# A change to a kernel

A Trainium2 kernel in Tile. Each change is traced through the code before it is run; then its result is given, and at the end why.

## The inputs

From the reference program:

~~~python
D_MODEL = 2048
BATCH = 1
SEQ = 1024
DEPTH = 1
ATT_HEAD_DIM = D_MODEL // 16
ATT_HEADS = 8
ATT_KV_HEADS = 2
ATT_WIDTH = ATT_HEADS * ATT_HEAD_DIM
ATT_KV_WIDTH = ATT_KV_HEADS * ATT_HEAD_DIM
WINDOW = 128
ATT_BLOCK = 128
ROPE_THETA = 10000.0
M_HEADS = 4
M_V_DIM = D_MODEL // 8
M_QK_DIM = M_V_DIM // 2
M_WIDTH = M_HEADS * M_V_DIM
M_QK_WIDTH = M_HEADS * M_QK_DIM
M_CHUNK = 64
MIX_WIDTH = ATT_WIDTH + M_WIDTH
IN_SIZES = (ATT_WIDTH, ATT_KV_WIDTH, ATT_KV_WIDTH, M_QK_WIDTH, M_QK_WIDTH, M_WIDTH, M_WIDTH, 4 * M_HEADS)
IN_WIDTH = ATT_WIDTH + 2 * ATT_KV_WIDTH + 2 * M_QK_WIDTH + 2 * M_WIDTH + 4 * M_HEADS
N_EXPERTS = 16
EXPERT_FF = D_MODEL // 2
CAPACITY_FACTOR = 2
EPS = 1e-6
kernel_name = "hymba_style_swa_mlstm_ec_moe_encoder"
_drawn_inputs = setup_inputs
def setup_inputs(seed: int = 0) -> dict:
    key = jax.random.key(seed)
    ks = jax.random.split(key, 16)
    f32 = jnp.float32
    nrm = lambda k, shape, scale: jax.random.normal(k, shape, f32) * scale
    f_bias = jnp.linspace(3.0, 6.0, M_HEADS, dtype=f32)
    gate_noise = nrm(ks[5], (DEPTH, 4, M_HEADS), 0.1)
    b_gates = gate_noise + jnp.stack([jnp.zeros((M_HEADS,), f32), jnp.zeros((M_HEADS,), f32), f_bias, f_bias])[None]
    return {
        "x": nrm(ks[0], (BATCH, SEQ, D_MODEL), 1.0),
        "c": nrm(ks[1], (BATCH, D_MODEL), 1.0),
        "w_ada": nrm(ks[2], (DEPTH, D_MODEL, 6 * D_MODEL), 0.5 * D_MODEL ** -0.5),
        "b_ada": nrm(ks[3], (DEPTH, 6 * D_MODEL), 0.01),
        "w_in": nrm(ks[4], (DEPTH, D_MODEL, IN_WIDTH), D_MODEL ** -0.5),
        "b_gates": b_gates,
        "q_gain": 1.0 + nrm(ks[6], (DEPTH, ATT_HEAD_DIM), 0.1),
        "k_gain": 1.0 + nrm(ks[7], (DEPTH, ATT_HEAD_DIM), 0.1),
        "sink": nrm(ks[8], (DEPTH, ATT_HEADS), 1.0),
        "m_gain": 1.0 + nrm(ks[9], (DEPTH, M_WIDTH), 0.1),
        "w_out": nrm(ks[10], (DEPTH, MIX_WIDTH, D_MODEL), MIX_WIDTH ** -0.5),
        "w_router": nrm(ks[11], (DEPTH, D_MODEL, N_EXPERTS), D_MODEL ** -0.5),
        "w_gate": nrm(ks[12], (DEPTH, N_EXPERTS, D_MODEL, EXPERT_FF), D_MODEL ** -0.5),
        "w_up": nrm(ks[13], (DEPTH, N_EXPERTS, D_MODEL, EXPERT_FF), D_MODEL ** -0.5),
        "w_down": nrm(ks[14], (DEPTH, N_EXPERTS, EXPERT_FF, D_MODEL), EXPERT_FF ** -0.5),
    }
def setup_inputs(seed=0):
    import zlib
    import numpy as np
    out = dict(_drawn_inputs(seed))
    spreads = {}
    factors = {'b_ada': 5.603, 'q_gain': 8.0, 'k_gain': 8.0, 'sink': 8.0, 'm_gain': 4.556}
    for name, (base, spread) in spreads.items():
        noise = np.random.default_rng([zlib.crc32(name.encode()), seed]).standard_normal(out[name].shape)
        drawn = base * np.exp(spread * noise) if base else spread * noise
        out[name] = __import__('jax').numpy.asarray(drawn.astype(out[name].dtype))
    for name, factor in factors.items():
        out[name] = (out[name] * factor).astype(out[name].dtype)
    return out
~~~

## The kernel

This version passes the check below. Parts that the changes do not touch are left out, as marked.

~~~python
import math
from contextlib import ExitStack, nullcontext
import numpy as np
import concourse.bass as bass
import concourse.tile as tile
from concourse import mybir
from concourse._compat import with_exitstack
F32 = mybir.dt.float32
F32R = mybir.dt.float32r
BF = mybir.dt.bfloat16
I32 = mybir.dt.int32
AF = mybir.ActivationFunctionType
OP = mybir.AluOpType
AX = mybir.AxisListType
PSUM = bass.MemoryType.PSUM
D = 2048
S = 1024
DH = 128
KT = D // 128
NT = S // 128
IN_W = 4624
AQ, AK, AV, MQ, MK, MV, MO, MG = 0, 1024, 1280, 1536, 2048, 2560, 3584, 4608
EPS = 1e-6
QSCALE = DH ** -0.5
BIG = 1e30
# ... lines 26 to 34 stand in the diff
PACE, PACEQ = 1.75, 0.5
YB = 5
NLO = 3
def _dram(nc, name, shape, dt=F32):
    return nc.dram_tensor(name, shape, dt, kind="Internal").ap()
def view(ap, offset, dims):
    return bass.AP(tensor=ap.tensor, offset=ap.offset + offset, ap=dims)
class Filler:
    def __init__(self):
        self.queue = []
    def add(self, gen):
        self.queue.append(gen)
    def step(self, n=1):
        while n and self.queue:
            try:
                next(self.queue[0])
                n -= 1
            except StopIteration:
                self.queue.pop(0)
    def drain(self):
        while self.queue:
            self.step()
@with_exitstack
def tile_kernel(ctx: ExitStack, tc: tile.TileContext, x, c, w_ada, b_ada, w_in, b_gates, q_gain, k_gain, sink,
                m_gain, w_out, w_router, w_gate, w_up, w_down, cosT, sinT, ident_in, near, after, out,
# ... lines 60 to 82 left out
    consts = ctx.enter_context(tc.tile_pool(name="consts", bufs=1))
# ... lines 84 to 89 left out
    def rsqrt(dst, src, tmp):
        nc.scalar.activation(tmp, src, AF.Ln)
        nc.scalar.activation(dst, tmp, AF.Exp, scale=-0.5)
        nc.vector.tensor_mul(tmp, dst, dst)
        nc.vector.tensor_mul(tmp, tmp, src)
        nc.vector.tensor_scalar(tmp, tmp, -0.5, 1.5, op0=OP.mult, op1=OP.add)
        nc.vector.tensor_mul(dst, dst, tmp)
    def bank(tag="s", pool=None, dt=F32):
        pool = pool or (psA if tag == "acc" else psB)
        return pool.tile([128, 512], dt, name=tag, tag=tag)
    ident = consts.tile([128, 128], F32, name="ident")
    nc.scalar.dma_start(ident, ident_in)
# ... lines 102 to 121 left out
    nc.scalar.activation(ce, craw, AF.Exp, scale=-1.0)
# ... lines 123 to 131 left out
    pt = bank("t")
    nc.tensor.transpose(pt[:, 0:108], rows, ident[0:108, 0:108])
    nc.vector.tensor_copy(cols, pt[:, 0:108])
    nc.vector.tensor_scalar(qg, cols[:, 96:98], QSCALE, None, op0=OP.mult)
    nc.vector.tensor_copy(kg, cols[:, 98:100])
    ada_fill, att_fill = Filler(), Filler()
# ... lines 138 to 142 left out
    def quad(slot, dt=F32R):
        pool = mx if slot < 5 else hpool
        return pool.tile([128, 4, S], dt, name=f"quad{slot}", tag=f"quad{slot}")
# ... lines 146 to 150 left out
    def ada_unit(pool, u, rows_at_once, eng, alu):
        acc = pool.tile([128, 512], F32, name="ada_acc", bufs=2 if pool is ae else 1)
        for j0 in range(0, 16, rows_at_once):
# ... lines 154 to 156 left out
            for j in range(rows_at_once):
                k = j0 + j
                if k == 0:
                    alu.tensor_scalar(acc, t[:, j], csil[:, 0:1], None, op0=OP.mult)
                else:
                    alu.scalar_tensor_tensor(acc, t[:, j], csil[:, k:k + 1], acc, op0=OP.mult, op1=OP.add)
            yield None
        yield acc
    def ada_col(pool, u, dst, bcol, plus, rows_at_once, eng, ps=None, alu=nc.vector):
        acc = None
        for acc in ada_unit(pool, u, rows_at_once, eng, alu):
            if acc is None:
                yield
        ps = bank("t") if ps is None else ps
# ... lines 171 to 174 left out
    def ada_row(pool, u, rows_at_once, eng):
        col = pool.tile([128, 4], F32, name="ada_c", bufs=2)
        yield from ada_col(pool, u, col, b_col[:, 4 * u:4 * u + 4], 0.0, rows_at_once, eng)
        ps = bank("t")
        nc.tensor.transpose(ps[0:4, 0:128], col, ident)
# ... lines 180 to 183 left out
    ae_cm = tc.tile_pool(name="adae", bufs=3, side="right")
    ae = ae_cm.__enter__()
    ps_scale = bank("s")
    with tc.tile_pool(name="xp", bufs=1, side="right") as xp:
        epsc = xp.tile([128, 1], F32, name="epsc")
        nc.vector.memset(epsc, EPS)
        def x_scale(i):
# ... lines 191 to 194 left out
            for q in range(2):
                sq = wp.tile([128, 1024], BF, name="ev", tag="ev", bufs=2)
                nc.scalar.activation(sq, xt[:, q * 1024:(q + 1) * 1024], AF.Square, accum_out=ss[:, q:q + 1])
            nc.vector.tensor_scalar(ss[:, 4:5], ss[:, 0:1], ss[:, 1:2], 1.0 / D, op0=OP.add, op1=OP.mult)
            nc.scalar.activation(ss[:, 2:3], ss[:, 4:5], AF.Ln, bias=epsc)
            nc.vector.tensor_scalar(ss[:, 1:2], ss[:, 4:5], EPS, None, op0=OP.add)
            nc.scalar.activation(ss[:, 2:3], ss[:, 2:3], AF.Exp, scale=-0.5)
            nc.vector.tensor_scalar(ss[:, 3:4], ss[:, 2:3], ss[:, 2:3], ss[:, 1:2], op0=OP.mult, op1=OP.mult)
            nc.vector.tensor_scalar(ss[:, 3:4], ss[:, 3:4], -0.5, 1.5, op0=OP.mult, op1=OP.add)
            nc.vector.tensor_scalar(dg, ident, ss[:, 2:3], ss[:, 3:4], op0=OP.mult, op1=OP.mult)
            return xt, dg
        ahead = [x_scale(i) for i in range(XL)]
        for i in range(NT):
# ... lines 208 to 210 left out
            for q in range(4):
                ps = bank(XB[(4 * i + q) % len(XB)])
# ... lines 213 to 217 left out
                nc.scalar.copy(dst, p3)
# ... lines 219 to 221 left out
    bp_cm = tc.tile_pool(name="bias", bufs=1)
# ... lines 223 to 225 left out
    def gate_prep(pool):
# ... lines 227 to 235 left out
        nc.scalar.activation(gf, gf, AF.Exp, scale=-1.0)
# ... lines 237 to 263 left out
        rt = t64("grt", 16).rearrange("p (a c) -> p a c", a=2)
        for d in range(2):
            nc.sync.dma_start(rt[32 * d:32 * d + 4], view(red_d, 32 * d, [[8, 4], [64, 2], [1, 8]]))
# ... lines 267 to 269 left out
        for i in range(8):
            nc.vector.scalar_tensor_tensor(mp[0:4, i + 1:i + 2], mp[0:4, i:i + 1], rt[0:4, 1, i:i + 1],
                                           rt[0:4, 0, i:i + 1], op0=OP.max, op1=OP.add)
            j = 7 - i
            nc.vector.scalar_tensor_tensor(mp[32:36, j:j + 1], mp[32:36, j + 1:j + 2], rt[32:36, 1, j:j + 1],
                                           rt[32:36, 0, j:j + 1], op0=OP.max, op1=OP.add)
# ... lines 276 to 283 left out
        nc.vector.tensor_scalar(mcol[:, 2:3], mcol[:, 1:2], -1.0, None, op0=OP.mult)
        nc.scalar.activation(mcol[:, 3:4], mcol[:, 0:1], AF.Exp, bias=mcol[:, 2:3])
        nc.sync.dma_start(al_d, mcol[:, 3:4])
        e = t64("gf")
        nc.scalar.activation(e, M, AF.Exp, bias=mcol[:, 0:1], scale=-1.0)
        nc.sync.dma_start(e_d, e)
        nc.vector.tensor_add(b, b, M)
        nc.scalar.activation(b, b, AF.Exp, scale=-1.0)
        es = t64("gi")
        nc.scalar.activation(es, a, AF.Exp, bias=mcol[:, 2:3])
        nc.sync.dma_start(alb, view(al_d, 0, [[0, 128], [1, 64]]))
        yield
        ps = bank("t")
        for i, t in enumerate((a, b, es)):
            nc.tensor.transpose(ps[:, i * 64:(i + 1) * 64], t, ident[0:64, 0:64])
# ... lines 299 to 302 left out
    def split(raw, kt, width, scale, perm=False):
        n = raw.shape[1]
        hi = wp.tile([128, n, width], F32R, name="w_hi", tag="w_hi")
        lo = wp.tile([128, n, width], F32R, name="w_lo", tag="w_lo")
        if scale is None:
            nc.scalar.copy(hi, raw)
            nc.vector.tensor_sub(lo, raw, hi)
            return hi, lo
        for j in range(n):
            k = kt + j
            s = scale[k // 4][:, k % 4:k % 4 + 1]
            r, h, l = raw[:, j, :width], hi[:, j], lo[:, j]
            parts = [(r, h, l)]
            if perm:
                parts = [(paired(r, x, False), paired(h, x, True), paired(l, x, True)) for x in range(2)]
            for r, h, l in parts:
                nc.scalar.mul(h, r, s)
                nc.vector.scalar_tensor_tensor(l, r, s, h, op0=OP.mult, op1=OP.subtract)
        return hi, lo
    def bias_step(accv, raw, kt):
        for j in range(raw.shape[1]):
            s = sh1[:, kt + j:kt + j + 1]
            if kt + j == 0:
                nc.vector.tensor_scalar(accv, raw[:, j], s, None, op0=OP.mult)
            else:
                nc.vector.scalar_tensor_tensor(accv, raw[:, j], s, accv, op0=OP.mult, op1=OP.add)
    def load_w(pool, col0, width, kt, n, name, bufs=None):
        raw = pool.tile([128, n, width], F32, name=name, tag=name, bufs=bufs)
        nc.sync.dma_start(raw, view(w_in, kt * 128 * IN_W + col0, [[IN_W, 128], [128 * IN_W, n], [1, width]]))
        return raw
    def bias_cols(accv, nsub, perm=False):
        if perm:
            acc0, accv = accv, bp.tile([128, 256], F32, name="accq", tag="accq", bufs=1)
            for x in range(2):
                nc.scalar.copy(paired(accv, x, True), paired(acc0, x, False))
        ps = bank("t")
# ... lines 339 to 342 left out
        nc.scalar.copy(col[:, 0:nsub], ps[:, 0:nsub])
        return col
    def mm3(ps, ah, al, bh, bl, start, stop):
        nc.tensor.matmul(ps, ah, bh, start=start, stop=False)
        nc.tensor.matmul(ps, ah, bl, start=False, stop=False)
        return nc.tensor.matmul(ps, al, bh, start=False, stop=stop)
# ... lines 349 to 351 left out
    def block_T(col0, evac, shifted=True, before=None, pace=PACE, perm=False):
# ... lines 353 to 356 left out
        for kk in range(8):
# ... lines 358 to 360 left out
            raw = load_w(wp, col0, 256, kt, 2, "w_raw", bufs=4)
# ... lines 362 to 365 left out
            hi, lo = split(raw, kt, nsub * 128, sc1p, perm)
# ... lines 367 to 380 left out
    def block_N(col0, dst):
        accv = accv_tile(512)
        brow = bp.tile([128, 512], F32, name="brow", tag="brow", bufs=1)
        for th in range(2):
            accs = [bank("acc") for _ in range(4)]
            for kt in range(KT):
                raw = load_w(wp, col0, 512, kt, 1, "w_raw", bufs=4)
                hi, lo = split(raw, kt, 512, sc1p)
# ... lines 389 to 421 left out
    with tc.tile_pool(name="early", bufs=1, side="right") as ep:
# ... lines 423 to 431 left out
        for g in range(4):
            gg, hi = graw[:, :, 4 * g:4 * g + 4], gw[:, :, 32 * g:32 * g + 4]
# ... lines 434 to 444 left out
    ada_fill.drain()
    ae_cm.__exit__(None, None, None)
    def with_shift(col0, width, base, evac, perm=False):
        nsub = max(width // 128, 1)
        accv = accv_tile(width)
        for kk in range(8):
            t = ap.tile([128, 2, 512], F32, name="ada_w")
            raw = t[:, :, 0:width]
# ... lines 453 to 520 left out
        nc.scalar.activation(ps, ps, AF.Identity, bias=col)
# ... lines 522 to 525 left out
        nc.scalar.activation(ps, ps, AF.Identity, bias=col)
# ... lines 527 to 534 left out
    with tc.tile_pool(name="rope", bufs=1, side="right") as rp:
# ... lines 536 to 550 left out
        att_fill.drain()
    at_cm = tc.tile_pool(name="att", bufs=2, side="right")
    at = at_cm.__enter__()
    def attention():
        for g in range(2):
# ... lines 556 to 559 left out
            for n in range(NT):
                lo, hi = max(n - 1, 0), min(n + 2, NT)
# ... lines 562 to 567 left out
                P = []
                for h in range(4):
                    ps = bank("s")
                    nc.tensor.matmul(ps[:, 0:nk], q[:, h], kT[:, lo * 128:hi * 128], start=True, stop=True)
                    p = at.tile([128, 384], F32, name="P", tag="P", bufs=4)
                    nc.vector.tensor_tensor_reduce(p[:, 0:nk], ps[:, 0:nk], maskA[:, m0:m0 + nk], 1.0,
                                                   sinkb[:, 4 * g + h:4 * g + h + 1], op0=OP.add, op1=OP.max,
                                                   accum_out=st[:, 0, h:h + 1])
                    P.append(p)
                    if h % 2:
# ... lines 578 to 581 left out
                        for e in (h - 1, h):
                            nc.scalar.activation(P[e][:, 0:nk], P[e][:, 0:nk], AF.Exp, bias=st[:, 1, e:e + 1],
                                                 accum_out=st[:, 3, e:e + 1])
# ... lines 585 to 609 left out
        def mk_evac(sub, half, ps, col, b=b):
# ... lines 611 to 613 left out
        def mq_evac(sub, half, ps, col, b=b):
# ... lines 615 to 624 left out
    for b in range(4):
        def mo_evac(sub, half, ps, col, b=b):
            o = ev_tile()
            last_sigmoid[0] = nc.scalar.activation(o, ps, AF.Sigmoid, bias=col)
            nc.scalar.dma_start(smo_d[2 * b + sub, :, half * 512:(half + 1) * 512], o)
        block_T(MO + 256 * b, mo_evac)
    att_fill.drain()
    ada_fill.drain()
    with tc.issue_after(last_sigmoid[0].ins):
# ... lines 634 to 641 left out
    work = quad(0, F32)
    g1b = work[:, 0:2].rearrange("p a b -> p (a b)")
    mxh4, mxl4 = zip(*[(quad(a), quad(b)) for a, b in ((1, 3), (2, 4))])
    def mix_tile(k, raw=None):
        whole = raw is None
        if whole:
            raw = work[:, 2 + k % 2]
            nc.sync.dma_start(raw, mix_d[k])
        h, l = (t[k % 8 // 4][:, k % 4] for t in (mxh4, mxl4))
        n = S if whole else 512
        for ts in [slice(i, i + n) for i in range(0, S, n)]:
            nc.scalar.copy(h[:, ts], raw[:, ts])
            nc.vector.tensor_sub(l[:, ts], raw[:, ts], h[:, ts])
        return h, l
    raw_load = [None]
    def out_block(tg, nb, mixes, k0, accs=None, tts=range(4)):
        if k0 == 0 and tg == 1:
            nc.sync.dma_start(g1b[:, nb * 512:(nb + 1) * 512], view(mod_d, nb * 512, [[0, 128], [1, 512]]))
        begin = accs is None
        accs = accs or [bank("acc") for _ in tts]
        for k in range(8):
            raw = wp.tile([128, 1, 512], F32, name="w_raw", tag="w_raw", bufs=4)
            raw_load[0] = nc.sync.dma_start(raw[:, 0], w_out[(k0 + k) * 128:(k0 + k + 1) * 128,
                                                             nb * 512:(nb + 1) * 512])
            nc.gpsimd.tensor_mul(raw[:, 0], raw[:, 0], g1b[:, nb * 512:(nb + 1) * 512])
            hi, lo = split(raw, k, 512, None)
            if mixes[k] is None:
                mixes[k] = mix_tile(k0 + k)
            h, l = mixes[k]
            for acc, tt in zip(accs, tts):
                ts = slice((tg * 4 + tt) * 128, (tg * 4 + tt + 1) * 128)
                mm3(acc, h[:, ts], l[:, ts], hi[:, 0], lo[:, 0], begin and k == 0, k == 7 and k0 + tg + nb > 0)
            yield
        yield accs
    def mlstm(ml):
        msk = ml.tile([128, 2, 128], F32, name="msk", tag="msk", bufs=1)
        nc.sync.dma_start(msk, after)
        for h in range(4):
# ... lines 680 to 697 left out
            for c in range(NT):
                cs = slice(c * 128, (c + 1) * 128)
                if c % 4 == 0:
                    pk = bank("s")
                pks = pk[:, (c % 4) * 128:(c % 4 + 1) * 128]
                nc.tensor.transpose(pks, kT[:, cs], ident)
                for d in range(2):
# ... lines 705 to 707 left out
                    nc.scalar.mul(ke[:, d, cs], pks, gcol[:, 2, r:r + 1])
                if c % 4 == 3:
                    hf = slice((c - 3) * 128, (c + 1) * 128)
                    for d in range(2):
                        nc.scalar.activation(E[:, d, hf], E[:, d, hf], AF.Exp, scale=-1.0)
                        nc.gpsimd.tensor_mul(qe[:, d, hf], qT[:, hf], qe[:, d, hf])
                    yield
            for i in range(NT - 1):
                for d in range(2):
# ... lines 717 to 719 left out
                    pu = bank("s" if d else "t")
# ... lines 721 to 723 left out
                    else:
                        nc.vector.scalar_tensor_tensor(C[:, d, n], C[:, d, c], alb[:, r:r + 1], pu[:, 0:257],
                                                       op0=OP.mult, op1=OP.add)
                yield
            for g in range(2):
                hf = slice(g * 512, (g + 1) * 512)
                pq = bank("s")
# ... lines 731 to 736 left out
            for c in range(NT):
                cs = slice(c * 128, (c + 1) * 128)
                pn = []
                for d in range(2):
                    p = bank("s" if d else "t")
# ... lines 742 to 749 left out
                nc.vector.scalar_tensor_tensor(st[:, 2:4, c], den, -1.0, den, op0=OP.mult, op1=OP.max)
# ... lines 751 to 753 left out
                nc.scalar.mul(t1, pn[0][:, 0:256], st[:, 2, c:c + 1])
                nc.vector.scalar_tensor_tensor(hs[:, c], pn[1][:, 0:256], st[:, 3, c:c + 1], t1,
                                               op0=OP.mult, op1=OP.add)
                nc.scalar.activation(t1, hs[:, c], AF.Square, scale=1.0 / 16.0, accum_out=st[:, 4, c:c + 1])
# ... lines 758 to 761 left out
            for c in range(0, NT, 2):
                pT = bank("t")
                for i in range(2):
                    nc.scalar.mul(hs[:, c + i], hs[:, c + i], st[:, 6, c + i:c + i + 1])
                    for v in range(2):
                        nc.tensor.transpose(pT[:, v * 256 + i * 128:v * 256 + (i + 1) * 128],
                                            hs[:, c + i, v * 128:(v + 1) * 128], ident)
                for v in range(2):
                    o = smo[:, v, c * 128:(c + 2) * 128]
                    nc.vector.scalar_tensor_tensor(o, pT[:, v * 256:(v + 1) * 256],
                                                   cols[:, 100 + 2 * h + v:101 + 2 * h + v], o,
                                                   op0=OP.mult, op1=OP.mult)
# ... lines 774 to 780 left out
    with tc.tile_pool(name="ml", bufs=1, side="right") as ml:
        m_fill = Filler()
        m_fill.add(mlstm(ml))
        for tg, nb in [(1, 0), (1, 1), (1, 2), (1, 3), (0, 1), (0, 2), (0, 3), (0, 0)]:
                accs = None
                for k, accs in enumerate(out_block(tg, nb, mixes, 0)):
                    if accs is None and (tg == 0 or nb or k > 1):
                        m_fill.step(5)
                if tg + nb == 0:
                    held = accs
                    break
                for tt in range(4):
                    o = ev_tile()
                    r = (tg * 4 + tt) * 128
                    nc.sync.dma_start(o, x[r:r + 128, nb * 512:(nb + 1) * 512])
                    nc.vector.tensor_add(o, accs[tt], o)
                    nc.scalar.dma_start(pa_d[r:r + 128, nb * 512:(nb + 1) * 512], o)
        m_fill.drain()
# ... lines 799 to 803 left out
    rt = ctx.enter_context(tc.tile_pool(name="route", bufs=1, side="right"))
    ew = ctx.enter_context(tc.tile_pool(name="ew", bufs=8, side="right"))
    chunks = []
    def load_chunk(pool, tag, eng):
# ... lines 808 to 813 left out
        raw = pool.tile([128, 2, 1024], F32, name=tag, tag=tag)
        eng.dma_start(raw, view(src, off + 2 * half * ld, [[4 * ld, 128], [ld, 2], [1, 1024]]))
        chunks.append(raw)
# ... lines 817 to 819 left out
    o3_cm = tc.tile_pool(name="o3", bufs=2, side="right")
    o3 = o3_cm.__enter__()
# ... lines 822 to 826 left out
    pt = bank("t")
    nc.tensor.transpose(pt[:, 0:32], rows2, ident[0:32, 0:32])
    mcols = o3.tile([128, 32], F32, name="mcols", bufs=1)
    nc.vector.tensor_copy(mcols, pt[:, 0:32])
    pr = rt.tile([128, KT, 16], F32, name="hits", tag="hits", bufs=2)
    nc.vector.tensor_mul(pr, wr, mcols[:, 0:16, None].to_broadcast([128, KT, 16]))
    prs = o3.tile([128, 16], F32, name="prs", bufs=1)
    nc.vector.tensor_reduce(prs, pr.rearrange("p k e -> p e k"), axis=AX.X, op=OP.add)
    pt = bank("t")
    nc.tensor.matmul(pt[:, 0:16], ones, prs, start=True, stop=True)
    lbias = o3.tile([128, 16], F32, name="lbias", bufs=1)
    nc.vector.tensor_copy(lbias, pt[:, 0:16])
    nc.vector.tensor_scalar(mcols[:, 16:32], mcols[:, 16:32], 1.0, None, op0=OP.add)
    nc.vector.tensor_mul(wr, wr, mcols[:, 16:32, None].to_broadcast([128, KT, 16]))
    wr2 = o3.tile([128, KT, 32], F32R, name="wr2", bufs=1)
    nc.scalar.copy(wr2[:, :, 0:16], wr)
    nc.vector.tensor_sub(wr2[:, :, 16:32], wr, wr2[:, :, 0:16])
    fold = o3.tile([32, 16], F32, name="fold", bufs=1)
    nc.vector.tensor_add(fold, ident[0:32, 0:16], ident[0:32, 16:32])
    lgT = o3.tile([32, 4, 128], F32, name="lgT", bufs=1)
    sh2x = rt.tile([128, 16], F32, name="sh2x")
    sc2x = rt.tile([128, 16], F32, name="sc2x")
    for t, q in ((sh2x, 1), (sc2x, 2)):
        nc.sync.dma_start(t.rearrange("p (c j) -> p c j", c=4), view(mod_d, q * D, [[4, 128], [512, 4], [1, 4]]))
    nc.vector.tensor_scalar(sc2x, sc2x, 1.0, None, op0=OP.add)
    g2b = rt.tile([128, D], F32, name="g2b")
    nc.sync.dma_start(g2b, view(mod_d, 3 * D, [[0, 128], [1, D]]))
    ssq = o3.tile([128, NT, 4], F32, name="ssq", bufs=1)
    rs = rt.tile([128, 4, NT], F32, name="rs")
    aff = rt.tile([128, NT, 16], F32, name="aff")
    place = rt.tile([128, NT, 2], BF, name="place")
    info = rt.tile([128, NT, 16, 6], BF, name="info")
    rem = o3.tile([128, 4, 16], F32, name="rem", bufs=1)
    rrem = o3.tile([128, 4], F32, name="rrem", bufs=1)
    rpart = o3.tile([128, 4, 3], BF, name="rpart", bufs=1)
    iot = rt.tile([128, 128], F32, name="iot")
    nc.gpsimd.iota(iot, pattern=[[1, 128]], base=0, channel_multiplier=0, allow_small_or_imprecise_dtypes=True)
    pcol = o3.tile([128, 1], F32, name="pcol", bufs=1)
# ... lines 865 to 868 left out
    before = rt.tile([128, 128], BF, name="before")
    nc.gpsimd.memset(before, 1.0)
    nc.gpsimd.affine_select(before, before, pattern=[[-1, 128]], compare_op=OP.is_gt, fill=0.0, base=0,
                            channel_multiplier=1)
    r_fill = Filler()
    def affinities(g):
        gs = slice(*GROUPS[g])
        n = gs.stop - gs.start
        nc.vector.tensor_reduce(rs[:, 0, gs], ssq[:, gs], axis=AX.X, op=OP.add)
        nc.vector.tensor_scalar(rs[:, 1, gs], rs[:, 0, gs], 1.0 / D, EPS, op0=OP.mult, op1=OP.add)
        rsqrt(rs[:, 2, gs], rs[:, 1, gs], rs[:, 3, gs])
        L = aff[:, gs]
        ps = bank("t")
        for i in range(n):
            nc.tensor.matmul(ps[:, i * 16:(i + 1) * 16], lgT[:, (gs.start + i) % 4], fold, start=True, stop=True)
        nc.vector.tensor_mul(L, ps[:, 0:n * 16].rearrange("p (t e) -> p t e", e=16),
                             rs[:, 2, gs, None].to_broadcast([128, n, 16]))
        nc.vector.tensor_add(L, L, lbias[:, None, :].to_broadcast([128, n, 16]))
        nc.vector.tensor_reduce(rs[:, 0, gs], L, axis=AX.X, op=OP.max)
        nc.vector.tensor_sub(L, L, rs[:, 0, gs, None].to_broadcast([128, n, 16]))
        nc.scalar.activation(L, L, AF.Exp)
        nc.vector.tensor_reduce(rs[:, 0, gs], L, axis=AX.X, op=OP.add)
        nc.vector.reciprocal(rs[:, 0, gs], rs[:, 0, gs])
        nc.vector.tensor_mul(L, L, rs[:, 0, gs, None].to_broadcast([128, n, 16]))
    def parts(g):
        gs = slice(*GROUPS[g])
        n = gs.stop - gs.start
        v, r = aff[:, gs], rs[:, 2, gs]
        rp, rm, rr = rpart[:, 0:n], rem[:, 0:n], rrem[:, 0:n]
        for i in range(3):
            nc.gpsimd.tensor_copy(info[:, gs, :, i], v)
            nc.gpsimd.tensor_copy(rp[:, :, i], r)
            nc.gpsimd.tensor_copy(info[:, gs, :, 3 + i], rp[:, :, i:i + 1].to_broadcast([128, n, 16]))
            if i < 2:
                nc.gpsimd.tensor_sub(rm, v, info[:, gs, :, i])
                nc.gpsimd.tensor_sub(rr, r, rp[:, :, i])
                v, r = rm, rr
    def spread(e, t0, t1):
        ps = bank("s")
        for i in range(t0, t1):
            nc.tensor.transpose(ps[:, (i - t0) * 128:(i - t0 + 1) * 128], aff[:, i, e:e + 1].to_broadcast([128, 128]),
                                ident)
        return ps
    def count(cnt, e, i, row, own, t0, t1, c):
        a = aff[:, i, e:e + 1]
        def add(part, op, c):
            hits = rt.tile([128, 512], BF, name="hits", bufs=2)
            nc.vector.tensor_scalar(hits[:, part], row[:, part], a, 0.0, op0=op, op1=OP.add,
                                    accum_out=cnt[:, i, c:c + 1])
        if not own:
            add(slice(0, (t1 - t0) * 128), OP.is_ge if i >= t1 else OP.is_gt, c)
            return
        k = (i - t0) * 128
        if k:
            add(slice(0, k), OP.is_ge, 0)
        add(slice(k, (t1 - t0) * 128), OP.is_gt, 1)
        hits = rt.tile([128, 512], BF, name="hits", bufs=2)
        nc.vector.scalar_tensor_tensor(hits[:, 0:128], row[:, k:k + 128], a, before, op0=OP.is_equal, op1=OP.mult,
                                       accum_out=cnt[:, i, 2:3])
    def rank(cnt, e, groups, g):
        t0, t1 = groups[g]
        for h in range(g + 1):
            row = spread(e, *groups[h])
            for i in range(0 if h == g else t0, t1):
# ... lines 933 to 963 stand in the diff
            nc.tensor.transpose(ps[:, b * 128:(b + 1) * 128], xr[:, b * 128:(b + 1) * 128], ident)
        xh = o3.tile([128, 512], F32R, name="xTh", bufs=XTB)
        xl = o3.tile([128, 512], F32R, name="xTl", bufs=XTL)
        nc.scalar.copy(xh, ps)
        nc.vector.tensor_sub(xl, ps, xh)
        sq = rt.tile([128, 512], BF, name="hits", bufs=2)
        nc.scalar.activation(sq, xr, AF.Square, accum_out=ssq[:, t, nb:nb + 1])
        yield
        pl = bank("t")
        for b in range(4):
            for i, xp in enumerate((xh, xl)):
                nc.tensor.matmul(pl[0:32, 0:128], wr2[:, nb * 4 + b], xp[:, b * 128:(b + 1) * 128],
                                 start=b + i == 0, stop=b + i == 4)
        if nb == 0:
            nc.vector.tensor_copy(lgT[:, t % 4], pl[0:32, 0:128])
        else:
            nc.vector.tensor_add(lgT[:, t % 4], lgT[:, t % 4], pl[0:32, 0:128])
        yield
    for tg, nb, tts in [(tg, nb, range(4)) for tg in range(2) for nb in range(4)][:-1] + [(1, 3, (0, 1)), (1, 3, (2, 3))]:
        ns = slice(nb * 512, (nb + 1) * 512)
        pre = []
        accs = None
        first_block, last = tg + nb == 0, tg == 1 and nb == 3
        for k, accs in enumerate(out_block(tg, nb, mixes, 8, held if first_block else None, tts)):
            r_fill.step(2)
            if len(chunks) < 8 and nb and k % 2:
                with tc.issue_after(raw_load[0].ins):
                    load_next()
# ... lines 992 to 999 stand in the diff
                pre.append(xr)
        if last:
            r_fill.drain()
        for xr, acc in zip(pre, accs):
# ... lines 1004 to 1017 stand in the diff
            xq = ev_tile()
            src = xr.rearrange("t (p j) -> t p j", j=4)
            (nc.gpsimd.tensor_copy if tts[0] == 2 else nc.scalar.copy)(xq.rearrange("t (j p) -> t p j", j=4), src)
            stored = nc.sync.dma_start(x1p_d[r, ns], xq)
        if not last:
# ... lines 1023 to 1031 stand in the diff
            parts(0)
    o3_cm.__exit__(None, None, None)
    mx_cm.__exit__(None, None, None)
    wp_cm.__exit__(None, None, None)
    mc_cm.__exit__(None, None, None)
    if upto <= 3:
        return
    tp = ctx.enter_context(tc.tile_pool(name="top", bufs=1, side="right"))
    tri = tp.tile([128, 128], BF, name="tri")
    nc.gpsimd.memset(tri, 1.0)
    nc.gpsimd.affine_select(tri, tri, pattern=[[1, 128]], compare_op=OP.is_ge, fill=0.0, base=0, channel_multiplier=-1)
    onb = tp.tile([128, 128], BF, name="onb")
    nc.gpsimd.memset(onb, 1.0)
    slot = tp.tile([128, NT, 16], F32, name="slot")
    ew2 = ctx.enter_context(tc.tile_pool(name="ew2", bufs=RING - 8))
    with tc.issue_after(stored.ins):
        for _ in range(4):
            load_next()
# ... lines 1050 to 1065 stand in the diff
        nc.vector.tensor_tensor(ge[:, 0:NT, 1], aff, tb, OP.is_equal)
        yield
        gx = tp.tile([128, NT + 1, 2, 16], BF, name="gx")
        nc.vector.memset(gx[:, 0], 0.0)
        for i in range(NT):
            nc.vector.tensor_add(gx[:, i + 1], gx[:, i], ge[:, i])
            if i == 3:
                yield
        pp = bank("t")
        ppv = pp[:, 0:288].rearrange("p (i a e) -> p i a e", a=2, e=16)
        nc.tensor.matmul(pp[:, 0:288], onb, gx.rearrange("p i a e -> p (i a e)"), start=True, stop=False)
        nc.tensor.matmul(pp[:, 0:256], tri, ge[:, 0:NT].rearrange("p i a e -> p (i a e)"), start=False, stop=True)
        yield
        rk = tp.tile([128, NT + 1, 2, 16], F32, name="rk")
        nc.vector.tensor_scalar(rk, ppv, -1000.0, None, op0=OP.add)
        cg = tp.tile([128, 16], F32, name="cg")
        nc.vector.tensor_copy(cg, ppv[:, NT, 0])
# ... lines 1083 to 1089 stand in the diff
        nc.vector.tensor_tensor(oh, iot[:, None, :].to_broadcast([128, NT, 128]),
                                slot[:, :, e:e + 1].to_broadcast([128, NT, 128]), OP.is_equal)
        pm = bank("t")
        for i in range(NT):
            nc.tensor.matmul(pm[:, 0:2], oh[:, i], place[:, i], start=i == 0, stop=i == NT - 1)
        mt = mo_p.tile([128, 12], F32, name="mt", bufs=3)
        nc.vector.tensor_copy(mt[:, 0:2], pm[:, 0:2])
        idx = mo_p.tile([128, 1], I32, name="idx", bufs=3)
        p["at"] = nc.vector.scalar_tensor_tensor(idx, mt[:, 0:1], 128.0, mt[:, 1:2], op0=OP.mult, op1=OP.add)
        xg = mo_p.tile([128, D], F32, name="xg")
        p["fetch"] = nc.gpsimd.indirect_dma_start(out=xg, out_offset=None, in_=x1p_d,
                                                  in_offset=bass.IndirectOffsetOnAxis(ap=idx[:, :1], axis=0))
        yield
        pv = bank("t")
        for i in range(NT):
# ... lines 1105 to 1111 stand in the diff
        p["xh"], p["xl"] = [], []
        for q in range(4):
            xh = mo_p.tile([128, 4, 128], F32R, name=f"xh{q}")
            xl = mo_p.tile([128, 4, 128], F32R, name=f"xl{q}")
            ps = bank("t")
            tmp = mo_p.tile([128, 512], F32, name="xtmp", bufs=2)
            with tc.issue_after(after.ins) if after else nullcontext():
                for b in range(4):
                    nc.tensor.transpose(ps[:, b * 128:(b + 1) * 128],
                                        p["xg"][:, (4 * q + b) * 128:(4 * q + b + 1) * 128], ident)
# ... lines 1122 to 1132 stand in the diff
    def chunk():
        for half in range(2):
            raw = chunks[todo[0]]
            todo[0] += 1
            for j in range(2):
                hi = mo_p.tile([128, 1024], F32R, name="ehi", bufs=4)
# ... lines 1139 to 1149 stand in the diff
        yt = mo_p.tile([128, D], F32, name="y")
        for w in range(2):
            acc = [bank("acc") for _ in range(2)]
            for cc in range(4):
                for j, hi, lo in chunk():
                    k = 4 * cc + j
                    for q in range(2):
                        qs = slice(q * 512, (q + 1) * 512)
                        p["last"] = mm3(acc[q], p["xh"][cc][:, j], p["xl"][cc][:, j], hi[:, qs], lo[:, qs],
                                        k == 0, k == KT - 1)
                    side.step()
            if w == 0:
                sg = [yt[:, q * 512:(q + 1) * 512] for q in range(2)]
# ... lines 1163 to 1170 left out
    def hidden_T(p):
        p["hh"], p["hl"] = [], []
        for q in range(2):
            ps = bank("s")
            for b in range(4):
                nc.tensor.transpose(ps[:, b * 128:(b + 1) * 128], p["hid"][q][:, b * 128:(b + 1) * 128], ident)
# ... lines 1177 to 1179 left out
            nc.scalar.copy(hh, p3)
# ... lines 1181 to 1184 left out
    def down(p, side):
        y = p["y"]
        for half in range(2):
            acc = [bank("s") for _ in range(2)]
            for cc in range(2):
                for j, hi, lo in chunk():
                    for q in range(2):
                        qs = slice(q * 512, (q + 1) * 512)
                        mm3(acc[q], p["hh"][cc][:, j], p["hl"][cc][:, j], hi[:, qs], lo[:, qs],
                            cc + j == 0, cc == 1 and j == 3)
                    side.step()
            for q in range(2):
                qs = slice(half * 1024 + q * 512, half * 1024 + (q + 1) * 512)
                nc.vector.scalar_tensor_tensor(y[:, qs], acc[q], p["mt"][:, 9:10], g2b[:, qs],
# ... lines 1199 to 1229 stand in the diff
        side.step()
        next(ht)
        side.step()
        next(ht)
        down(P[e], side)
        side.drain()
_INS = ["x", "c", "w_ada", "b_ada", "w_in", "b_gates", "q_gain", "k_gain", "sink", "m_gain", "w_out", "w_router",
        "w_gate", "w_up", "w_down"]
def _constants():
    f = np.float32
    power = (np.arange(0, DH, 2, dtype=f) / f(DH)).astype(np.float64)
    inv = f(1.0) / (10000.0 ** power).astype(f)
    ang = (np.arange(S, dtype=f)[:, None] * inv[None, :]).astype(f)
    cos, sin = np.cos(ang).astype(f).T, np.sin(ang).astype(f).T
# ... lines 1244 to 1246 left out
    after = np.stack([np.where(t >= s, 0.0, BIG), np.where(t <= s, 0.0, BIG)], 1).astype(f)
    return {
        "cosT": np.concatenate([cos, cos], 0), "sinT": np.concatenate([sin, sin], 0),
        "ident": np.eye(128, dtype=f), "near": near, "after": after,
# ... lines 1251 to 1260 left out
def kernel(**inputs):
    import concourse.bacc as _bacc
    from concourse.bass_utils import run_bass_kernel_spmd as _run
# ... lines 1264 to 1269 left out
~~~

## The check

Each version is built for the chip and then run in the instruction-level simulator with its race detector on. The run must end, and the outputs must be finite and agree with the reference within bounds. A version can fail by a data race, a semaphore race, a deadlock, NaN or inf, wrong values, a read of memory that it has not written, or a refusal by the build. The simulator fills memory that was never written with NaN and refuses most reads of bytes that still belong to an earlier tile. Tile gives a tile its slot at its first write; tiles of one tag take their slots in the order in which the code first writes them, while other ready work may be reordered; a deadlock over slots is found when the kernel is built.

## Change 1, to the kernel above

~~~diff
--- before.py
+++ after.py
@@ -26,9 +26,9 @@
 RING = 14
 RB = 1
 XTB = 2
-XTL = 1
-XRB = 4
-LATE = 3
+XTL = 2
+XRB = 2
+DIGITS = 12
 GROUPS = ((0, 4), (4, 6), (6, 8))
 XL = 2
 XB = ["acc", "acc", "t", "acc"]
@@ -933,31 +933,11 @@
                 own = groups[h][0] <= i < groups[h][1]
                 count(cnt, e, i, row, own, *groups[h], 3 + (h if i >= groups[h][1] else h - 1))
                 yield
-    cnt = [rt.tile([128, NT, 5], F32, name=f"cnt{e}") for e in range(2)]
-    for t in cnt:
-        nc.gpsimd.memset(t, 0.0)
+    cnt = rt.tile([128, NT, 5], F32, name="cnt")
+    nc.gpsimd.memset(cnt, 0.0)
     def run(gen):
         for _ in gen:
             pass
-    best = rt.tile([16, 128], F32, name="best")
-    pace = {"n": 0}
-    def largest(buf, paced=False):
-        for i in range(16):
-            with tc.issue_after(pace["lo"].ins) if paced else nullcontext():
-                nc.vector.max(best[:, 8 * i:8 * i + 8], buf)
-                if i < 15:
-                    nc.vector.match_replace(buf, best[:, 8 * i:8 * i + 8], buf, -1.0)
-            yield
-    def by_expert(g):
-        ps = bank("s")
-        for i in range(4):
-            nc.tensor.transpose(ps[0:16, i * 128:(i + 1) * 128], aff[:, 4 * g + i], ident)
-        return ps
-    def presort():
-        buf = o3.tile([16, 512], F32, name="affT", bufs=1)
-        nc.scalar.copy(buf, by_expert(0)[0:16])
-        yield
-        yield from largest(buf)
     def residual(t, nb, xr):
         ps = bank("s")
         for b in range(4):
@@ -992,8 +972,8 @@
             if 4 <= k < 4 + len(tts):
                 i = k - 4
                 r = (tg * 4 + tts[i]) * 128
-                if first_block:
-                    xr = work[:, 2 + i // 2, i % 2 * 512:(i % 2 + 1) * 512]
+                if first_block or i < 2:
+                    xr = work[:, 2 + (i // 2 if first_block else nb % 2), i % 2 * 512:(i % 2 + 1) * 512]
                 else:
                     xr = o3.tile([128, 512], F32, name="xr", bufs=XRB)
                 nc.sync.dma_start(xr, (x if first_block else pa_d)[r:r + 128, ns])
@@ -1004,14 +984,16 @@
             nc.vector.tensor_add(xr, acc, xr)
         res = [residual(tg * 4 + tt, nb, xr) for tt, xr in zip(tts, pre)]
         if last:
-            g = 1 if tts[0] == 0 else 2
             for i in (0, 1, 0, 1):
                 next(res[i])
-            affinities(g)
-            run(rank(cnt[0], 0, GROUPS, g))
-            if g == 1:
-                run(rank(cnt[1], 1, GROUPS, g))
-            parts(g)
+            if tts[0] == 0:
+                affinities(1)
+                parts(1)
+            else:
+                run(rank(cnt, 0, GROUPS, 1))
+                affinities(2)
+                run(rank(cnt, 0, GROUPS, 2))
+                parts(2)
         for tt, xr in zip(tts, pre):
             r = slice((tg * 4 + tt) * 128, (tg * 4 + tt + 1) * 128)
             nc.sync.dma_start(out[r, ns], xr)
@@ -1023,9 +1005,7 @@
             for r in res:
                 r_fill.add(r)
         if tg == 1 and nb == 0:
-            for e in range(2):
-                run(rank(cnt[e], e, GROUPS, 0))
-            r_fill.add(presort())
+            run(rank(cnt, 0, GROUPS, 0))
         if nb == 3 and tg == 0:
             r_fill.drain()
             affinities(0)
@@ -1050,16 +1030,52 @@
     mo_p = ctx.enter_context(tc.tile_pool(name="moe", bufs=1))
     todo = [0]
     def select(tp):
-        buf = tp.tile([16, 640], F32, name="affT")
+        same = tp.tile([128, 8, 16], F32, name="same")
+        nc.vector.tensor_reduce(same[:, 0], ident.rearrange("p (t e) -> p e t", e=16), axis=AX.X, op=OP.add)
+        nc.vector.tensor_copy(same[:, 1:8], same[:, 0:1].to_broadcast([128, 7, 16]))
+        same = same.rearrange("p t e -> p (t e)")
+        steps = [4 ** 3, 4 ** 2, 4, 1]
+        n = len(steps) + DIGITS
+        low = -86
+        K = tp.tile([128, n, 3], F32, name="K")
+        cand = tp.tile([128, n + 1, 4], F32, name="cand")
+        nc.gpsimd.memset(cand[:, 0, 0:1], 2.0 ** low)
+        for i in range(n):
+            for c in range(1, 4):
+                if i == 0:
+                    nc.gpsimd.memset(cand[:, 0, c:c + 1], 2.0 ** (low + c * steps[0]))
+                else:
+                    f = 2.0 ** (c * steps[i]) if i < len(steps) else c * 4.0 ** -(i - len(steps) + 1)
+                    nc.gpsimd.memset(K[:, i, c - 1:c], f)
+        yield
+        pt = bank("t")
+        buf = tp.tile([128, 128], F32, name="affT")
         with tc.issue_after(P[0]["at"].ins):
-            nc.vector.tensor_copy(buf[:, 512:640], best)
-        nc.scalar.copy(buf[:, 0:512], by_expert(1)[0:16])
-        yield
-        yield from largest(buf, True)
+            nc.tensor.transpose(pt[:, 0:128], aff.rearrange("p t e -> p (t e)"), ident)
+            nc.scalar.mul(buf, pt[:, 0:128], 2.0 ** 64)
+        pc = bank("s")
+        hits = tp.tile([128, 128], BF, name="hits2")
+        found = tp.tile([128, n, 3], F32, name="found")
+        for i in range(n):
+            T = cand[:, i, 0:1]
+            if i == len(steps):
+                nc.vector.tensor_scalar(K[:, i:], K[:, i:], T, None, op0=OP.mult)
+            if i:
+                nc.vector.tensor_scalar(cand[:, i, 1:4], K[:, i], T, None, op0=OP.mult if i < len(steps) else OP.add)
+            for c in range(3):
+                nc.vector.tensor_scalar(hits, buf, cand[:, i, c + 1:c + 2], 0.0, op0=OP.is_ge, op1=OP.add,
+                                        accum_out=found[:, i, c:c + 1])
+            ps = pc[:, 3 * i:3 * i + 3]
+            nc.tensor.matmul(ps, same, found[:, i], start=True, stop=True)
+            nc.vector.scalar_tensor_tensor(cand[:, i, 1:4], ps, 127.5, cand[:, i, 1:4], op0=OP.is_ge, op1=OP.mult)
+            nc.vector.tensor_reduce(cand[:, i + 1, 0:1], cand[:, i], axis=AX.X, op=OP.max)
+            yield
+        T = cand[:, n, 0:1]
+        nc.vector.scalar_tensor_tensor(cand[:, n, 1:2], T, 2.0 ** low, T, op0=OP.is_gt, op1=OP.mult)
         pt = bank("t")
-        nc.tensor.transpose(pt[:, 0:16], best[:, 127:128].to_broadcast([16, 128]), ident[0:16, 0:16])
+        nc.tensor.transpose(pt[:, 0:16], cand[0:16, n, 1:2].to_broadcast([16, 128]), ident[0:16, 0:16])
         thr = tp.tile([128, 16], F32, name="thr")
-        nc.vector.tensor_copy(thr, pt[:, 0:16])
+        nc.scalar.mul(thr, pt[:, 0:16], 2.0 ** -64)
         tb = thr[:, None, :].to_broadcast([128, NT, 16])
         ge = tp.tile([128, NT + 1, 2, 16], BF, name="ge")
         nc.vector.tensor_tensor(ge[:, 0:NT, 0], aff, tb, OP.is_gt)
@@ -1083,7 +1099,7 @@
         nc.vector.tensor_add(rk[:, 0:NT, 1], rk[:, 0:NT, 1], cg[:, None, :].to_broadcast([128, NT, 16]))
         nc.vector.tensor_mul(rk[:, 0:NT], rk[:, 0:NT], ge[:, 0:NT])
         nc.vector.tensor_add(rk[:, 0:NT, 0], rk[:, 0:NT, 0], rk[:, 0:NT, 1])
-        nc.vector.tensor_scalar(slot[:, :, 2:16], rk[:, 0:NT, 0, 2:16], 999.0, None, op0=OP.add)
+        nc.vector.tensor_scalar(slot[:, :, 1:16], rk[:, 0:NT, 0, 1:16], 999.0, None, op0=OP.add)
         yield
     def prep(e, p):
         oh = mo_p.tile([128, NT, 128], BF, name="oh")
@@ -1105,7 +1121,11 @@
             nc.tensor.matmul(pv[:, 0:6], oh[:, i], info[:, i, e], start=i == 0, stop=i == NT - 1)
         nc.vector.tensor_reduce(mt[:, 9:11], pv[:, 0:6].rearrange("p (a b) -> p a b", a=2), axis=AX.X, op=OP.add)
         for q in range(4):
-            nc.scalar.mul(xg[:, q * 512:(q + 1) * 512], xg[:, q * 512:(q + 1) * 512], mt[:, 10:11])
+            xq = xg[:, q * 512:(q + 1) * 512]
+            if e == 0 and q % 2:
+                nc.vector.tensor_scalar(xq, xq, mt[:, 10:11], None, op0=OP.mult)
+            else:
+                nc.scalar.mul(xq, xq, mt[:, 10:11])
         p.update(mt=mt, idx=idx, xg=xg)
         yield
     def tokens_T(p, after=None):
@@ -1122,11 +1142,15 @@
             for b in range(4):
                 k = 4 * q + b
                 bs = slice(b * 128, (b + 1) * 128)
-                nc.scalar.activation(tmp[:, bs], ps[:, bs], AF.Identity, scale=sc2x[:, k:k + 1],
-                                     bias=sh2x[:, k:k + 1])
+                if after is None and b % 2:
+                    nc.vector.tensor_scalar(tmp[:, bs], ps[:, bs], sc2x[:, k:k + 1], sh2x[:, k:k + 1],
+                                            op0=OP.mult, op1=OP.add)
+                else:
+                    nc.scalar.activation(tmp[:, bs], ps[:, bs], AF.Identity, scale=sc2x[:, k:k + 1],
+                                         bias=sh2x[:, k:k + 1])
             t3 = tmp.rearrange("p (k n) -> p k n", k=4)
             nc.scalar.copy(xh, t3)
-            nc.vector.tensor_sub(xl, t3, xh)
+            p["made"] = nc.vector.tensor_sub(xl, t3, xh)
             p["xh"].append(xh)
             p["xl"].append(xl)
             yield
@@ -1139,11 +1163,8 @@
                 lo = mo_p.tile([128, 1024], F32R, name="elo", bufs=NLO)
                 nc.scalar.copy(hi, raw[:, j])
                 with tc.issue_after(P[0]["at"].ins) if todo[0] < 3 else nullcontext():
-                    pace["lo"] = nc.vector.tensor_sub(lo, raw[:, j], hi)
+                    nc.vector.tensor_sub(lo, raw[:, j], hi)
                 yield 2 * half + j, hi, lo
-                pace["n"] += 1
-                if pace["n"] % LATE == 0:
-                    late.step()
             load_next()
     def gate_up(p, side):
         accs = []
@@ -1199,31 +1220,22 @@
                                                op0=OP.mult, op1=OP.mult)
         nc.gpsimd.indirect_dma_start(out=out, out_offset=bass.IndirectOffsetOnAxis(ap=p["idx"][:, :1], axis=0),
                                      in_=y, in_offset=None, compute_op=OP.add)
-    def second():
-        with tc.issue_after(P[0]["at"].ins):
-            yield from rank(cnt[1], 1, GROUPS, 2)
-        nc.vector.tensor_reduce(slot[:, :, 1], cnt[1], axis=AX.X, op=OP.add)
     P = [{} for _ in range(16)]
-    first, side, late = Filler(), Filler(), Filler()
-    nc.vector.tensor_reduce(slot[:, :, 0], cnt[0], axis=AX.X, op=OP.add)
+    first, side = Filler(), Filler()
+    nc.vector.tensor_reduce(slot[:, :, 0], cnt, axis=AX.X, op=OP.add)
     first.add(prep(0, P[0]))
     first.drain()
     with tc.issue_after(P[0]["fetch"].ins):
         while len(chunks) < RING:
             load_next(nc.gpsimd)
-    side.add(second())
     first.add(tokens_T(P[0]))
     first.drain()
-    side.add(prep(1, P[1]))
-    late.add(select(tp))
-    late.add(prep(2, P[2]))
+    side.add(select(tp))
     for e in range(16):
-        if 1 < e < 15:
+        if e < 15:
             side.add(prep(e + 1, P[e + 1]))
         gate_up(P[e], side)
-        if e:
-            late.drain()
-            side.drain()
+        side.drain()
         if e + 1 < 16:
             side.add(tokens_T(P[e + 1], P[e]["last"]))
         ht = hidden_T(P[e])
~~~

### Trace

1. Hunks in the diff's order.
 - Constants: `XTL` 1→2, `XRB` 4→2, `LATE` removed, `DIGITS = 12` added.
 - `cnt` becomes one tile; `best`, `pace`, `largest`, `by_expert` and `presort` are removed.
 - `xr` for `i < 2` now sits in `work[:, 2 + nb % 2]`.
 - The last blocks reorder `affinities`, `rank` and `parts`. Expert 1 is no longer ranked.
 - `select` becomes a radix-4 search using `same`, `K`, `cand`, `found`, `hits2`, `pc` (tag s) and `pt` (tag t).
 - `slot[:, :, 1:16]` replaces `2:16`.
 - `prep` and `tokens_T` move some work to Vector.
 - `chunk` loses its pacing, and the fillers are rescheduled.

2. Removed names. `pace` was used in `largest` and `chunk`, `late` in `chunk` and the main loop, and `best` in `select`. All those uses are deleted. `cnt` is indexed as one tile everywhere that is printed. `p["made"]` is never read. No printed line uses an undefined name.

3. `xr` in `work`. Does a new load overwrite a tile still needed?
 - Block (0,0) fills `work[:,2]` and `work[:,3]` with four halves. Block (0,1) loads its i=0,1 into `work[:,3]`, the former i=2,3, at k=4 and k=5.
 - `r_fill.step(2)` runs first in each trip. k=0 takes both yields of res0. k=1 pops it and takes res1, k=2 takes res2, and k=3 takes res3.
 - The transposes and the Square that read `xr` precede the first yield, so every read is traced by k=3. The `out` and `xq` reads are traced at the end of block (0,0).
 - The load at k=4 comes later in program order, and the tracked WAR dependency orders it.
 - A middle trip, (1,1), takes row 3, last used by (0,3) and drained there. (1,0) takes row 2.
 - The last two blocks both use row 3. The first finishes its reads at its end, before the second's k=4.

4. Does `mix_tile` clash, since it stages in `work[:, 2 + k % 2]`? In `out_block` it runs only when `mixes[k] is None`, which is false after the first block has filled all eight, or those of them still None. The change alters only non-first blocks. `g1b` is rows 0 and 1, untouched.

5. `XRB = 2`. Non-first blocks draw only i=2,3 from tag `xr`. The next block's first writes come at k=6 and k=7, after the older residuals were traced by k=3, so the release precedes the allocation. The half blocks draw none. The space change in `o3` is +2 KiB for `xTl`, −4 KiB for `xr` and −2 KiB for `affT`, so it shrinks.

6. Ranking order for expert 0. Group 0 ranks at (1,0), after `affinities(0)` at (0,3). In the last half, `rank(...,1)` reads `aff` 0..5, written by `affinities(0)` and `affinities(1)`. Then `affinities(2)` writes 6,7 and `rank(...,2)` follows. `lgT` slots 0,1 serve tokens 4,5 and slots 2,3 serve 6,7. Columns of `cnt`: for g=2, h=2, i=0 the column is 3+1=4, while h=1 gave 3, so there is no overlap.

7. `same`. The reduce over t of `ident[p, t*16+e]` gives 1 where p%16==e. The copy fills t=1..7 from t=0 on disjoint bytes. The matmul therefore sums counts over the eight partitions of an expert and returns the total to all of them. Counts are at most 1024, exact in fp32.

8. Written before read? `K[:, 0]` is never written; reads are `K[:, i]` for i≥1 and `K[:, 4:]`. `cand[:,0]` has all four columns from memsets. `cand[:,i,1:4]` comes from `tensor_scalar`, column 0 from the previous reduce, and `cand[:,16,1:2]` from the final op. `found[:, i]` has its three columns filled before the matmul.

9. Overflow or wrong range?
 - Affinities are at most 1, so `buf` is at most 2^64. At i=0 the candidates are 2^-22, 2^42 and 2^106; the last counts 0 and becomes 0.
 - At i=1, T is at most 2^42 and the largest candidate is 2^90. At i=2, T is at most 2^64, giving at most 2^76. No inf arises.
 - The smallest fp32 subnormal times 2^64 is 2^-85, above 2^-86. If fewer than 128 values are positive, T stays 2^-86 and the final `is_gt` turns it to 0, the true threshold.

10. Precision. i=4 adds c·T/4 and i=15 adds c·2^-24·T. After i=14 the gap is 2^-22 T, two or more representable steps narrowed to one choice; the last digit's c=2 adds exactly 2^-23. Odd c may round, but each rounded candidate is itself tested, so T stays valid and reaches the 128th largest value. `127.5` with `is_ge` means at least 128, which equals 1024·2/16. Scaling back by 2^-64 is a power of two, so `is_equal` against `aff` holds on exact bits.

11. PSUM. `pc` holds 48 fp32 columns, 192 bytes of one bank. Each matmul has start=True; the Trainium skill's page "PSUM — Partial Sum Buffer" says this clears written-bits of the bank but not data, and nothing accumulates there. Vector reads `ps` before the next `cand`, so next `found` and next matmul follow by data. The same bank is serialised by Tile.

12. Can `pc`, live across sixteen yields, deadlock tag s? It is stepped only inside `gate_up(P[0])`, whose `acc` banks have another tag, and `side.drain()` precedes `hidden_T`, the next user of s. `prep(1)` uses t after select. The first `pt` is released after `buf`. No cycle forms.

13. Does `issue_after(P[0]["at"].ins)` around a transpose and a Scalar mul matter? The edge applies to that instruction's engine, Vector, so none is added; `aff` is complete by data dependency.

14. Operands. `transpose(pt[:, 0:16], cand[0:16, n, 1:2].to_broadcast([16, 128]), ident[0:16, 0:16])` yields [128,16], and column e is expert e. `tokens_T` on Vector reads one PSUM tensor with two fp32 pointer scalars, which page "VectorE: DVE Perf Modes" requires to share a dtype; they do. ScalarE and Vector read one bank there, a collision risk that bank-level dependencies serialise. `hits2` is BF while its accumulator is F32, as in `count`.

15. Slots and schedule. `slot[:,:,1]` now comes from `select`, and `prep(1)` is queued behind it. `prep(e+1)` overwrites `xg` only after `tokens_T(P[e])` was traced. For e=0 that was drained beforehand. New tiles in `tp` total 512+192+272+512+256+192 = 1936 bytes, less than the old 2560-byte `affT`.

16. Weighing. No fault was found. The riskiest access is the reload of `work[:, 3]` in block (0,1), closed by the residual reads traced by k=3. The search's numeric edges are closed by the 2^64 scaling and the final `is_gt`. The forecast is a pass, with residual doubt in left-out lines.

Verdict before the run: it passes the check (chance of passing: 87 in 100).

### Result

The version passed the check.

## Why change 1 passed

A near version produced NaN or inf:

~~~text
NonfiniteError: K_14026 has 256 nonfinite elements, 66.66666666666666%
~~~

From that version to this one:

~~~diff
--- before.py
+++ after.py
@@ -1036,9 +1036,16 @@
         same = same.rearrange("p t e -> p (t e)")
         steps = [4 ** 3, 4 ** 2, 4, 1]
-        K = tp.tile([128, len(steps) + DIGITS, 3], F32, name="K")
-        for i in range(len(steps) + DIGITS):
-            for c in range(3):
-                f = 2.0 ** ((c + 1) * steps[i]) if i < len(steps) else (c + 1) * 4.0 ** -(i - len(steps) + 1)
-                nc.gpsimd.memset(K[:, i, c:c + 1], f)
+        n = len(steps) + DIGITS
+        low = -86
+        K = tp.tile([128, n, 3], F32, name="K")
+        cand = tp.tile([128, n + 1, 4], F32, name="cand")
+        nc.gpsimd.memset(cand[:, 0, 0:1], 2.0 ** low)
+        for i in range(n):
+            for c in range(1, 4):
+                if i == 0:
+                    nc.gpsimd.memset(cand[:, 0, c:c + 1], 2.0 ** (low + c * steps[0]))
+                else:
+                    f = 2.0 ** (c * steps[i]) if i < len(steps) else c * 4.0 ** -(i - len(steps) + 1)
+                    nc.gpsimd.memset(K[:, i, c - 1:c], f)
         yield
         pt = bank("t")
@@ -1049,13 +1056,11 @@
         pc = bank("s")
         hits = tp.tile([128, 128], BF, name="hits2")
-        n = len(steps) + DIGITS
-        cand = tp.tile([128, n + 1, 4], F32, name="cand")
         found = tp.tile([128, n, 3], F32, name="found")
-        nc.gpsimd.memset(cand[:, 0, 0:1], 2.0 ** -86)
         for i in range(n):
             T = cand[:, i, 0:1]
             if i == len(steps):
                 nc.vector.tensor_scalar(K[:, i:], K[:, i:], T, None, op0=OP.mult)
-            nc.vector.tensor_scalar(cand[:, i, 1:4], K[:, i], T, None, op0=OP.mult if i < len(steps) else OP.add)
+            if i:
+                nc.vector.tensor_scalar(cand[:, i, 1:4], K[:, i], T, None, op0=OP.mult if i < len(steps) else OP.add)
             for c in range(3):
                 nc.vector.tensor_scalar(hits, buf, cand[:, i, c + 1:c + 2], 0.0, op0=OP.is_ge, op1=OP.add,
@@ -1067,5 +1072,5 @@
             yield
         T = cand[:, n, 0:1]
-        nc.vector.scalar_tensor_tensor(cand[:, n, 1:2], T, 2.0 ** -86, T, op0=OP.is_gt, op1=OP.mult)
+        nc.vector.scalar_tensor_tensor(cand[:, n, 1:2], T, 2.0 ** low, T, op0=OP.is_gt, op1=OP.mult)
         pt = bank("t")
         nc.tensor.transpose(pt[:, 0:16], cand[0:16, n, 1:2].to_broadcast([16, 128]), ident[0:16, 0:16])
~~~

The place most likely to break is the first step of the new threshold search in `select`. With `steps[0]` equal to 64 and c from 1 to 3, the near version stored factors 2^64, 2^128 and 2^192 in `K[:, 0]`, then multiplied by T = 2^-86. The last two factors exceed fp32's range, although the products 2^42 and 2^106 would fit. Two infinite columns of three over 128 partitions are 256 of 384 elements. This is the message's 66.67%. The message names tile `K`, and only its row 0 holds factors beyond fp32's range, so the operand is `K[:, 0]`, read by the first `tensor_scalar`.

The passing version writes the products directly with `2.0 ** (low + c * steps[0])`, giving 2^-22, 2^42 and 2^106. It skips the multiplication with `if i:`, so the unwritten `K[:, 0]` is never read.

Later steps stay finite. The largest remaining factor is 2^48. Scaled affinities are at most 2^64, so T is at most 2^42 entering i=1, and the largest candidate there is 2^90. The deciding rule is fp32 range applied to stored intermediates as well as results. It comes from the code's arithmetic and the message.

The trace in hindsight. The forecast was right. Step 9 decided it by recomputing the i=0 candidates and the 2^90 bound; step 8 added that `K[:, 0]` is never written and never read. Recounted, the 1936 bytes, the 192-byte `pc` region and the 2^-85 subnormal bound hold. Step 10 has one slip: after i=14 the gap of 2^-22 T, with T the value on entering i=4, spans at most two representable steps, not "two or more". Step 4's "after the first block has filled all eight" rests on left-out lines. Steps 12 and 14 lean on the build for slots and bank ordering; the pass settles both for this build and the simulator, and leaves the chip open.

To carry over. When a search builds candidates from stored powers of two, check every stored factor against fp32 range as well as the product. When a row's initialisation is dropped, check that every read of that row is dropped too.
